# A change to a kernel

A Trainium2 kernel in Tile. Each change is traced through the code before it is run; then its result is given, and at the end why.

## The inputs

From the reference program:

~~~python
D_MODEL = 1024
BATCH = 1
SEQ = 512
DEPTH = 2
HEAD_DIM = 64
ROPE_THETA = 10000.0
EPS = 1e-6
NEG = -1e30
D_FF = 4 * D_MODEL
N_MEM = 256
MEM_HEADS = 4
NSA_HEADS = 12
NSA_KV_HEADS = 3
NSA_GQA = NSA_HEADS // NSA_KV_HEADS
CMP_BLOCK = 32
CMP_STRIDE = 16
CMP_HIDDEN = 256
SEL_BLOCK = 64
SEL_TOPK = 16
WINDOW = 512
NSA_Q_BLOCK = 32
SEL_FORCE = 1e9
DIL_PATTERNS = ((128, 1), (512, 4), (2048, 16))
N_DIL_GROUPS = 3
DIL_SLOTS = 8
DIL_Q_BLOCK = 64
N_A_LAYERS = DEPTH // 2
N_B_LAYERS = DEPTH - N_A_LAYERS
MEM_W = MEM_HEADS * HEAD_DIM
A_Q = NSA_HEADS * HEAD_DIM
A_KV = NSA_KV_HEADS * HEAD_DIM
A_GATES = 3 * NSA_HEADS
A_IN = A_Q + 6 * A_KV + MEM_W + A_GATES
A_OUT = A_Q + MEM_W
A_SPLITS = (A_Q, A_Q + A_KV, A_Q + 2 * A_KV, A_Q + 3 * A_KV, A_Q + 4 * A_KV, A_Q + 5 * A_KV, A_Q + 6 * A_KV, A_Q + 6 * A_KV + MEM_W)
B_Q = N_DIL_GROUPS * DIL_SLOTS * HEAD_DIM
B_IN = B_Q + MEM_W
B_OUT = DIL_SLOTS * HEAD_DIM + MEM_W
SHARED_KV = 2 * DIL_SLOTS * HEAD_DIM
~~~

The reference program's inputs, by name, type and shape:

~~~text
x: float32 [1, 512, 1024]
mem: float32 [1, 256, 1024]
attn_norm: float32 [2, 1024]
mlp_norm: float32 [2, 1024]
w_up: float32 [2, 1024, 4096]
w_down: float32 [2, 4096, 1024]
mem_norm: float32 [2, 1024]
w_mem_kv: float32 [2, 1024, 512]
mem_q_norm: float32 [2, 64]
mem_k_norm: float32 [2, 64]
a_w_in: float32 [1, 1024, 2212]
a_w_out: float32 [1, 1024, 1024]
a_q_norm: float32 [1, 64]
a_k_norm: float32 [1, 3, 64]
a_cmp_pos: float32 [1, 2, 32, 64]
a_cmp_w1: float32 [1, 2, 2048, 256]
a_cmp_b1: float32 [1, 2, 256]
a_cmp_w2: float32 [1, 2, 256, 64]
a_cmp_b2: float32 [1, 2, 64]
kv_norm: float32 [1024]
w_kv_shared: float32 [1024, 1024]
kv_k_norm: float32 [64]
b_w_in: float32 [1, 1024, 1792]
b_w_out: float32 [1, 768, 1024]
b_q_norm: float32 [1, 3, 64]
~~~

## The kernel

This version passes the check below. Parts that the changes do not touch are left out, as marked.

~~~python
from contextlib import ExitStack
import numpy as np
import concourse.bass as bass
import concourse.tile as tile
from concourse import mybir
F32 = mybir.dt.float32
F32R = mybir.dt.float32r
AF = mybir.ActivationFunctionType
ALU = mybir.AluOpType
AX = mybir.AxisListType
P = 128
D = 1024
S = 512
NB = 4
KT = 8
HD = 64
EPS = 1e-6
NMEM = 256
NEGM = -1e30
GV = ["attn0", "mlp0", "kv", "attn1", "mlp1", "mem0", "mem1"]
GR = ["aq", "mq0", "mq1", "bq0", "bq1", "bq2", "ak1", "ak2", "ak0", "mk0", "mk1", "kk", "b2k", "b2v"]
NQ, NK = 6, 12
KN = float(np.sqrt(0.5 / HD))
def bcast(ap, dim, n):
    a = [list(x) for x in ap.ap]
    a.insert(dim, [0, n])
    return bass.AP(tensor=ap.tensor, offset=ap.offset, ap=a)
def kpair(ki):
    return ki.rearrange("p t d -> p (t d)")
RA = (2.0, 1.16, 1.46, 1.96)
RB = (1.58, 1.85, 1.49, 2.4, 1.9)
RC = (6.5, 0.6, 0.7)
WK = 0.12
WB = (26, 1)
DX = 10
PA = 13
PM = (0, 0, 1, 1, 2, 3, 4, 6)
DELAY = 5
NY, NZ = 6, 2
NW = 11
END, WAIT = object(), object()
def drain(*gens):
    for g in gens:
        for _ in g:
            pass
def chain(*gens):
    for g in gens:
        yield from g
def weave(main, fill, ratio):
    due, fill = 0.0, iter(fill)
    for _ in main:
        due += ratio
        while due >= 1.0:
            due -= 1.0
            if next(fill, END) is END:
                due = -1e9
        yield
    yield from fill
class Work:
    def __init__(self):
        self.q, self.done = [], set()
    def add(self, gen, name=None, when=None):
        self.q.append(self.mark(self.after(when, gen) if when else gen, name))
    def mark(self, gen, name):
        yield from gen
        self.done.add(name)
    @staticmethod
    def after(when, gen):
        while not when():
            yield WAIT
        yield from gen
    def step(self):
        while self.q:
            r = next(self.q[0], END)
            if r is not END:
                return r
            self.q.pop(0)
        return END
    def need(self, name):
        while name not in self.done:
            assert self.step() not in (END, WAIT) or name in self.done
class Item:
    def __init__(self, front, back, args, seg, need=None):
        self.front, self.back, self.args, self.seg, self.need = front, back, args, seg, need
def paced(gen, n):
    while True:
        for _ in range(n):
            yield
        next(gen, None)
def attend(items, work, side, ratios, seen, lag=1):
    late, due = [], 0.0
    def tick(it):
        nonlocal due
        side.step()
        due += ratios[it.seg]
        while due >= 1.0:
            due -= 1.0
            if work.step() in (END, WAIT):
                due = 0.0
    def back(it):
        it.back(*it.args, it.res)
        tick(it)
    for it in items:
        if it.need:
            work.need(it.need)
        it.res = it.front(*it.args)
        seen.append(it.seg)
        tick(it)
        late.append(it)
        if len(late) > lag:
            back(late.pop(0))
    for it in late:
        back(it)
def spread(a, b, at, every):
    a = list(a)
    for i, x in enumerate(b):
        a.insert(at + i * (every + 1), x)
    return a
class K:
    def __init__(self, ctx, tc, ins, out):
        self.tc, self.nc, self.ins, self.out = tc, tc.nc, ins, out
        ps = lambda n, b: ctx.enter_context(tc.tile_pool(name=n, bufs=b, space=bass.MemoryType.PSUM))
        sb = lambda n, b: ctx.enter_context(tc.tile_pool(name=n, bufs=b))
        self.pacc, self.pS, self.pT, self.pO = ps("acc", 2), ps("ps", 3), ps("pt", 2), ps("po", 1)
        self.one = sb("one", 1)
        self.sb = sb("sb", 1)
        self.dram = ctx.enter_context(tc.tile_pool(name="dram", bufs=1, space=bass.MemoryType.DRAM))
        self.n = 0
        self.ev = 3
        self.staged = []
        self.sums, self.marks = {}, []
        self.adds, self.far = self.blocks(), 5
        self.lab = "s"
    BUFS = dict(
        act=12, st=3, w=4, qk=8, pt4=4, p2=6, raw=2, tmp=4, sq=1, rb=1, tq=2, qki=2, ki=2, x=8, r1=1, r2=1, r3=1, r4=2, r5=2, r6=3, r7=2, nm=6, su=5, cr=6, c1=2, c2=2, nb=4,
        cs=2, stt=4, vcb=1, ab=1,
    )
    def t(self, tag, shape, dt=F32):
        self.n += 1
        return self.sb.tile(shape, dt, name=f"{self.lab}_{tag}_{self.n}", tag=tag, bufs=self.BUFS[tag])
    def ps(self, pool, shape, dt=F32):
        self.n += 1
        return pool.tile(shape, dt, name=f"{self.lab}_{pool.name}_{self.n}", tag=pool.name)
    def c(self, name, shape, dt=F32):
        return self.one.tile(shape, dt, name=name)
    def marked(self, f):
        return lambda *a, **k: self.marks.append(f(*a, **k))
    def rsqrt(self, t, out, n):
        nc = self.nc
        p = t.shape[0]
        shp = list(t.shape)
        ln = self.t("r1", shp)
        y0 = self.t("r2", shp)
        a = self.t("r3", shp)
        nc.scalar.activation(ln, t, AF.Ln)
        nc.scalar.activation(y0, ln, AF.Exp, scale=-0.5)
        nc.vector.tensor_tensor(out=a, in0=y0, in1=y0, op=ALU.mult)
        nc.vector.scalar_tensor_tensor(out=a, in0=a, scalar=-0.5, in1=t, op0=ALU.mult, op1=ALU.mult)
        nc.vector.scalar_tensor_tensor(out=out, in0=a, scalar=1.5, in1=y0, op0=ALU.add, op1=ALU.mult)
    def wdma(self, src):
        st = self.t("st", [P, src.shape[-1]])
        self.nc.sync.dma_start(st, src)
        return st
    def wload(self, src, lo="v"):
        st = self.wdma(src)
        w = self.t("w", [P, 2, src.shape[-1]], F32R)
        self.wsplit(w, st, lo)
        return w
    def wsplit(self, w, st, lo):
        nc = self.nc
        nc.scalar.activation(w[:, 0], st, AF.Copy)
        e = nc.vector if lo == "v" else nc.gpsimd
        e.tensor_tensor(out=w[:, 1], in0=st, in1=w[:, 0], op=ALU.subtract)
    def mm3(self, ps, lh, rh, start, stop, again=False):
        mm = self.nc.tensor.matmul
        mm(ps, lh[0], rh[0], start=start, stop=False, skip_group_check=again)
        mm(ps, lh[0], rh[1], start=False, stop=False, skip_group_check=again)
        mm(ps, lh[1], rh[0], start=False, stop=stop, skip_group_check=again)
    def gcol(self, gname):
        return self.gv[:, GV.index(gname)]
    def grow(self, name, n=1):
        i = GR.index(name)
        return self.gr[:, i : i + n]
    def part(self, dst, src, g):
        nc = self.nc
        nc.scalar.activation(dst[:, 0], src, AF.Copy, scale=g)
        nc.vector.scalar_tensor_tensor(
            out=dst[:, 1], in0=src, scalar=g, in1=dst[:, 0], op0=ALU.mult, op1=ALU.subtract
        )
    def xg(self, x, gname):
        g = self.gcol(gname)
        out = []
        for k in range(KT):
            a = self.t("act", [P, 2, S], F32R)
            self.part(a, x[k], g[:, k : k + 1])
            out.append(a)
        return out
    def split(self, dst, src, hi="a"):
        nc = self.nc
        if hi == "a":
            nc.scalar.activation(dst[:, 0], src, AF.Copy)
        else:
            nc.vector.tensor_copy(dst[:, 0], src)
        nc.vector.tensor_tensor(out=dst[:, 1], in0=src, in1=dst[:, 0], op=ALU.subtract)
    def proj(self, xg, wsrc, n, evac, blocks=NB, per=2, stat=None, banks=None, pool=None, lo="v", fine=False, hook=None, order=None, delay=DELAY):
        ws = []
        if not stat:
            stat = lambda k, b: [xg[k][:, h, b * P : (b + 1) * P] for h in (0, 1)]
        def step(ps, k, b):
            w = ws[k // per]
            o = (k % per) * n
            self.mm3(ps, stat(k, b), [w[:, h, o : o + n] for h in (0, 1)], k == 0, k == KT - 1)
        late = []
        def tick(n=delay):
            for x in list(late):
                x[0] += 1
                if x[0] >= n:
                    late.remove(x)
                    x[1]()
        def out(b, ps):
            f = evac(b, ps)
            if f:
                late.append([0, f])
        if banks:
            banks = [self.ps(p, [P, n]) for p in banks]
            for k in range(KT):
                if hook:
                    hook(k)
                o = (k % per) * n
                if k % per == 0 and fine:
                    st = self.staged.pop(0) if self.staged else self.wdma(wsrc[k // per])
                    ws.append(self.t("w", [P, 2, per * n], F32R))
                elif k % per == 0:
                    ws.append(self.wload(wsrc[k // per], lo[len(ws) % len(lo)]))
                w = ws[-1]
                if fine:
                    self.wsplit(w[:, :, o : o + n], st[:, o : o + n], lo[k % len(lo)])
                for b in range(blocks):
                    self.mm3(banks[b], stat(k, b), [w[:, h, o : o + n] for h in (0, 1)], k == 0, k == KT - 1)
                yield
            for b in range(blocks):
                out(b, banks[b])
                yield
                tick(1)
        nw = KT // per
        order = order or range(blocks)
        for b in [] if banks else order:
            ps = None
            for k in range(KT):
                if b == order[0]:
                    while len(ws) < min(nw, k // per + 2):
                        ws.append(self.wload(wsrc[len(ws)], lo[len(ws) % len(lo)]))
                if ps is None:
                    ps = self.ps(pool[b] if isinstance(pool, list) else pool or self.pacc, [P, n])
                step(ps, k, b)
                yield
                tick()
            out(b, ps)
            yield
        while late:
            tick()
            yield
    def setup(self):
        nc, ins = self.nc, self.ins
        z = self.t("raw", [P, S], mybir.dt.bfloat16)
        nc.vector.memset(z, 0.0)
        ps = self.ps(self.pO, [P, S])
        for _ in range(NW):
# ... lines 269 to 286 left out
        def view(p, *shape):
            nonlocal o
            n = int(np.prod(shape))
            v = c0[0:p, o : o + n]
            o += n
            ax = " ".join("abc"[: len(shape)])
            return v.rearrange(f"p ({ax}) -> p {ax}", **dict(zip("abc", shape)))
# ... lines 294 to 301 left out
    def xpart(self, k):
        a = self.t("act", [P, 2, S], F32R)
        self.part(a, self.x[k], self.gcol("attn0")[:, k : k + 1])
        self.xg0.append(a)
    def constants_in(self, i):
        nc, src = self.nc, self.ins["gr"]
        g = bass.AP(tensor=src.tensor, offset=src.offset, ap=[[0, P], [1, len(GR) * HD]])
        for d, a in ((self.c0, self.ins["c0"]), (self.gr, g)):
            self.tc.add_manual_dep(
                nc.gpsimd.dma_start(d, a).ins, i.ins.name,
                mybir.DependencyInfo(mybir.DependencyClass.Sync, mybir.DependencyReason.DATA), reason="start of a transfer",
            )
# ... lines 314 to 329 left out
    def setup_b(self):
        nc = self.nc
        m = self.t("st", [P, 768])
        nc.sync.dma_start(m, self.ins["c1"])
        c1 = self.t("ab", [P, 768], F32R)
        nc.vector.tensor_copy(c1, m)
        self.bm0 = c1[:, 0:256]
        self.bm12 = c1[:, 256:512].rearrange("p (a b) -> p a b", a=2)
        self.sel = c1[0:8, 512:768].rearrange("p (a b) -> p a b", a=2)
    def square(self, m, x, e=None):
        nc = self.nc
        e = e or nc.gpsimd
        q = self.t("p2", [P, S])
        i = nc.scalar.activation(q, x, AF.Square)
        if m == 0:
            self.sq = self.t("raw", [P, S])
            e.tensor_copy(self.sq, q)
        else:
            e.tensor_tensor(out=self.sq, in0=self.sq, in1=q, op=ALU.add)
        return i
    def stats_cols(self):
        ps = self.ps(self.pO, [P, NB])
        self.sumsq(ps, self.sq, True, True)
        return self.meancols(ps)
    def rcols(self, ms, n=NB):
        nc = self.nc
        self.n += 1
        t = self.c(f"tc{self.n}", [P, n])
        r = self.c(f"rc{self.n}", [P, n])
        e = self.c(f"ec{self.n}", [P, n, 2])
        nc.vector.tensor_copy(t, ms)
        for j in range(2):
            nc.vector.tensor_scalar(out=e[:, :, j], in0=t, scalar1=EPS * HD**j, scalar2=None, op0=ALU.mult)
        self.rsqrt(t, r, n)
        return r, e
    def sumsq(self, ps, sq, first, last):
        n = ps.shape[1]
        for b in range(n):
            self.nc.tensor.matmul(
                ps[:, b : b + 1], sq[:, b * P : (b + 1) * P], self.on1, start=first and b == 0, stop=last and b == n - 1
            )
    def meancols(self, ps):
        n = ps.shape[1]
        t = self.t("r7", [P, n])
        self.nc.vector.tensor_scalar(out=t, in0=ps, scalar1=1.0 / D, scalar2=EPS, op0=ALU.mult, op1=ALU.add)
        return self.rcols(t, n)
    def normf(self, raw, nh, e):
        nc = self.nc
        p = raw.shape[0]
        sq = self.t("sq", [p, nh, HD])
# ... lines 380 to 390 left out
    def rope(self, G, cs, e=None):
        e = e or self.nc.gpsimd
        p, nh, _ = G.shape
        B = self.t("rb", [p, nh, HD])
        h4 = lambda a: a.rearrange("p h (t d) -> p h t d", t=2)
        cb = lambda j: bcast(bcast(cs[:, j, :], 1, 2), 1, nh)
        e.tensor_tensor(out=h4(B), in0=h4(G), in1=cb(1), op=ALU.mult)
        e.tensor_tensor(out=h4(G), in0=h4(G), in1=cb(0), op=ALU.mult)
        e.tensor_tensor(out=G[:, :, 0:32], in0=G[:, :, 0:32], in1=B[:, :, 32:64], op=ALU.subtract)
        e.tensor_tensor(out=G[:, :, 32:64], in0=G[:, :, 32:64], in1=B[:, :, 0:32], op=ALU.add)
    def mem_stats(self):
# ... lines 402 to 414 left out
        return self.meancols(ss)
    def mem_kv(self, l, res, banks=None):
        nc, ins = self.nc, self.ins
        g = self.gcol(f"mem{l}")
        tiles = []
        for j in range(2):
            st = self.t("st", [P, 4, NMEM])
            nc.sync.dma_start(st, ins["memT"][j])
            for jj in range(2):
                a = self.t("act", [P, 2, 2, NMEM], F32R)
                for q in range(2):
                    k = j * 4 + jj * 2 + q
                    self.part(a[:, :, q, :], st[:, jj * 2 + q, :], g[:, k : k + 1])
                tiles.append(a)
        r, e = self.ms
        yield
        if l:
            kf = [[self.t("tmp", [P, 256]) for _ in range(2)] for _ in range(2)]
        else:
            t = self.t("act", [P, 2, 2, 256])
            kf = [[t[:, b, w, :] for w in range(2)] for b in range(2)]
        def evac(b, ps):
            nc.scalar.activation(kf[b][1], ps[:, 256:512], AF.Copy, scale=r[:, b : b + 1])
            f = self.normf(ps[:, 0:256], 4, e[:, b])
            nc.vector.tensor_tensor(
                out=kf[b][0].rearrange("p (h d) -> p h d", d=HD),
                in0=ps[:, 0:256].rearrange("p (h d) -> p h d", d=HD), in1=bcast(f, 2, HD), op=ALU.mult,
            )
        stat = lambda k, b: [tiles[k // 2][:, h, k % 2, b * P : (b + 1) * P] for h in (0, 1)]
        yield from self.proj(None, ins["w_mem"][l], 512, evac, blocks=2, stat=stat, lo=("v", "gv")[l], banks=banks or [self.pacc] * 2)
        res.append(kf)
    def mem_q(self, l, xg, wsrc, e, res):
        nc = self.nc
        q4 = [self.t("qk", [P, 2, S], F32R) for _ in range(2)]
        gq = self.grow(f"mq{l}")
        def evac(b, ps):
            f = self.normf(ps, 4, e[:, b])
            G = self.t("tq", [P, 4, HD])
            nc.vector.tensor_tensor(
                out=G, in0=ps.rearrange("p (h d) -> p h d", d=HD), in1=bcast(gq[:, 0], 1, 4), op=ALU.mult
            )
            blk = slice(b * P, (b + 1) * P)
            return self.q_out(G, f, [q4[0][:, :, blk], q4[1][:, :, blk]])
        yield from self.proj(xg, wsrc, 256, evac, per=4, lo="gv")
        res.append(q4)
    def mem_keys(self, l, kf, res):
        nc = self.nc
        gk = self.grow(f"mk{l}")
        kk = [self.t("qk", [P, 4, NMEM], F32R) for _ in range(2)]
        res.append(kk)
        for b in range(2):
            kg = self.t("tq", [P, 4, HD])
            nc.gpsimd.tensor_tensor(
                out=kg, in0=kf[0][b][0].rearrange("p (h d) -> p h d", d=HD), in1=bcast(gk[:, 0], 1, 4), op=ALU.mult
            )
            ki = self.t("qki", [P, 4, 2, HD], F32R)
            self.hilo(ki, kg)
            yield
            pt = self.ps(self.pT, [P, 4, P])
            for h in range(4):
                nc.tensor.transpose(pt[:, h, :].bitcast(F32R), kpair(ki[:, h]), self.idr)
            self.keys_out(pt, *[kk[hl][:, :, b * P : (b + 1) * P] for hl in (0, 1)])
            yield
    def mem_items(self, kf, qm, kk, outs, seg, need):
        nc = self.nc
        def front(h, ih):
            Sp = self.ps(self.pS, [P, 2, NMEM])
            for ii in range(2):
                i = ih * 2 + ii
                for hl in (0, 1):
                    nc.tensor.matmul(
                        Sp[:, ii, :], qm[0][h // 2][:, h % 2, i * P : (i + 1) * P], kk[0][hl][:, h, :],
                        start=hl == 0, stop=hl == 1,
                    )
            p, sm = self.soft(Sp, 2, NMEM)
            c = self.t("cr", [P, 2])
            nc.vector.reciprocal(out=c, in_=sm)
            for ii in range(2):
                self.pscale(p[:, ii, :], c[:, ii : ii + 1])
            return p
        pT = {}
        def back(h, ih, p):
            if ih == 0:
                pT[h] = self.t("pt4", [P, 2, S])
            pt = self.ps(self.pT, [P, 2, 2, P])
            for kb in range(2):
                for ii in range(2):
                    nc.tensor.transpose(pt[:, kb, ii, :], p[:, ii, kb * P : (kb + 1) * P], self.idf)
            self.evT(pT[h][:, :, ih * 256 : (ih + 1) * 256].rearrange("p k (i q) -> p k i q", q=P), pt)
            if h % 2 == 0 or ih == 0:
                return
            O = self.ps(self.pO, [P, S])
            for kb in range(2):
                for hp in range(2):
                    hh = h - 1 + hp
                    nc.tensor.matmul(
                        O[hp * 64 : hp * 64 + 64, :], kf[0][kb][1][:, hh * HD : (hh + 1) * HD], pT[hh][:, kb, :],
                        start=kb == 0, stop=kb == 1,
                    )
            oT = self.t("act", [P, 2, S], F32R)
            self.split(oT, O)
            outs.append(oT)
        return [Item(front, back, (h, ih), seg, need) for h in range(4) for ih in range(2)]
    def hilo(self, ki, src):
        nc = self.nc
        nc.scalar.activation(ki[:, :, 0, :], src, AF.Copy)
        nc.vector.tensor_tensor(out=ki[:, :, 1, :], in0=src, in1=ki[:, :, 0, :], op=ALU.subtract)
    def keys_out(self, pt, d0, d1):
        nc = self.nc
        nc.vector.tensor_copy(d0, pt)
        nc.scalar.activation(d1[0:64], pt[64:128], AF.Copy)
        nc.scalar.activation(d1[64:128], pt[0:64], AF.Copy)
    def soft(self, Sp, nb, n):
        nc = self.nc
        nm = self.t("nm", [P, nb])
        sm = self.t("su", [P, nb])
        nc.vector.tensor_reduce(out=nm, in_=Sp, axis=AX.X, op=ALU.max, negate=True)
        p = self.t("p2", [P, nb, n])
        for b in range(nb):
            self.marked(nc.scalar.activation)(
                p[:, b, :], Sp[:, b, :], AF.Exp, bias=nm[:, b : b + 1], accum_out=sm[:, b : b + 1]
            )
        return p, sm
    def pscale(self, p, c):
        self.nc.gpsimd.tensor_scalar(out=p, in0=p, scalar1=c, scalar2=1.0, op0=ALU.mult, op1=ALU.mult)
    def evT(self, dst, src):
        self.n += 1
        if self.n % self.ev == 0:
            self.nc.vector.tensor_copy(dst, src)
        else:
            self.nc.scalar.activation(dst, src, AF.Copy)
    def q_out(self, t, f, dsts, keys=None, e=None):
        nc = self.nc
        nh, nq = t.shape[1], 2 * len(dsts)
        (e or nc.gpsimd).tensor_tensor(out=t, in0=t, in1=bcast(f, 2, HD), op=ALU.mult)
        qi = self.t("qki", [P, nh, 2, HD], F32R)
        self.hilo(qi, t)
        def transposes():
# ... lines 553 to 564 left out
                pt = self.ps(self.pT, [P, 2, P])
                for h in range(2):
                    nc.tensor.transpose(pt[:, h, :].bitcast(F32R), kpair(qi[:, nq + h]), self.idr)
                self.keys_out(pt, *keys)
        return transposes
    def layer_a(self):
        nc, ins = self.nc, self.ins
        xg = self.xg0
        ab = self.t("ab", [P, 768])
        gt = ab[:, 0:144].rearrange("p (b g) -> p b g", b=NB)
        KC = self.c("KC", [P, 3, 2, 32], F32R)
        vc = ab[0:96, 144:208]
        raw0, st = [], []
        def evac0(b, ps):
            t = self.t("x", [P, 420])
            nc.scalar.activation(t, ps, AF.Copy, scale=st[0][:, b : b + 1])
            raw0.append(t)
            ga = gt[:, b, :]
            nc.vector.tensor_scalar(out=ga, in0=t[:, 384:420], scalar1=-1.0, scalar2=80.0, op0=ALU.mult, op1=ALU.min)
            nc.scalar.activation(ga, ga, AF.Exp)
            nc.vector.tensor_scalar(out=ga, in0=ga, scalar1=1.0, scalar2=None, op0=ALU.add)
            nc.vector.reciprocal(out=ga, in_=ga)
        ga, kf, qm, kk, oT, om = [[] for _ in range(3)], [], [], [], [], []
        x0 = self.x
        def hook(k):
            if k + 1 < KT:
                self.xpart(k + 1)
            i = self.square(k, x0[k], nc.vector)
            if k == KT // 2:
                self.constants_in(i)
            if k == KT - 1:
                self.setup2()
                st.extend(self.stats_cols())
                self.ms = self.mem_stats()
        self.xpart(0)
        p0 = self.proj_a(
            0, xg, st, ga[0], banks=[self.pacc] * 2 + [self.pS] * 2, lo="v", fine=True, hook=hook
        )
        for _ in range(KT):
            next(p0)
        drain(weave(p0, self.proj(xg, ins["w_a0"], 420, evac0, lo="g", pool=[self.pS, self.pacc, self.pacc, self.pS]), RC[0]))
        e = st[1]
        hidden, finish = self.compress(raw0, KC, vc)
        cmp = dict(KC=KC, vc=vc)
        work, seen, self.kf1 = Work(), [], []
        comp = chain(hidden(0, self.pacc), weave(hidden(1, self.pacc), finish(0), RC[1]), finish(1))
        work.add(weave(comp, chain(self.mem_kv(0, kf)), RC[2]), "cmp")
        work.add(self.proj_a(1, xg, st, ga[1]), "g1")
        work.add(self.proj_a(2, xg, st, ga[2]), "g2", lambda: seen.count(0) == 20)
        work.add(self.mem_q(0, xg, ins["w_am"], e, qm), None, lambda: seen.count(1) == 20)
        work.add(self.mem_keys(0, kf, kk), "mem")
        work.add(self.mem_kv(1, self.kf1))
        work.add(self.outpart(oT, 0, 4, ins["w_ao"], ins["xT"], 0))
        L, C = zip(*[self.attn_a(g, ga[g], gt, cmp, oT) for g in range(3)])
        M = self.mem_items(kf, qm, kk, om, 3, "mem")
        items = spread(L[0], C[0], 8, 0) + spread(L[1], C[1], 1, 1) + spread(L[2], C[2], 1, 1) + M
        slow = Work()
        slow.add(paced(self.adds, PA), None, lambda: len(seen) >= 12)
        attend(items, work, slow, RA, seen)
        while work.step() is not END:
            pass
        drain(self.outpart(oT + om, 4, 8, ins["w_ao"], None, 4))
    def compress(self, raw0, KC, vc):
        nc, ins = self.nc, self.ins
        acc = {}
        def hidden(which, pool):
            kc2 = [self.t("x", [P, S]) for _ in range(3)]
            for j in range(which, which + 2):
                pt = self.ps(self.pT, [P, S])
                for b in range(NB):
                    nc.tensor.transpose(pt[:, b * P : (b + 1) * P], raw0[b][:, j * P : (j + 1) * P], self.idf)
                for hh in range(2):
                    h = 2 * j + hh
                    if h // 3 != which:
                        continue
                    src = pt[hh * 64 : hh * 64 + 64, :]
                    nc.vector.tensor_copy(kc2[h % 3][0:64, :], src)
                    nc.scalar.activation(kc2[h % 3][64:128, 0 : S - 1], src[:, 1:], AF.Copy)
                yield
            ps = acc[which] = self.ps(pool, [96, 256])
            ws = []
            for j in range(4):
                while len(ws) < min(4, j + 2):
                    ws.append(self.wload(ins["w_c1"][which, len(ws)]))
                tbf = self.t("tmp", [P, 4, 3, 32])
                nc.gpsimd.memset(tbf[:, :, :, 31:32], 0.0)
                pj = bcast(self.pos[:, which, 4 * j : 4 * j + 4], 2, 31)
                for g in range(3):
                    src = kc2[g][:, 8 * j :]
                    src = bass.AP(tensor=src.tensor, offset=src.offset, ap=[list(src.ap[0]), [2, 4], [16, 31]])
                    nc.gpsimd.tensor_tensor(out=tbf[:, :, g, 0:31], in0=src, in1=pj, op=ALU.add)
                tb = self.t("qki", [P, 2, 4, 96], F32R)
                self.split(tb, tbf.rearrange("p i g c -> p i (g c)"))
                for i in range(4):
                    self.mm3(
                        ps, [tb[:, h, i, :] for h in (0, 1)],
                        [ws[j][:, h, i * 256 : (i + 1) * 256] for h in (0, 1)],
                        j == 0 and i == 0, j == 3 and i == 3,
                    )
                    if i % 2:
                        yield
        def finish(which):
            ps = acc[which]
            b1 = self.t("tmp", [96, 256])
            src = ins["b_c1"]
            nc.gpsimd.dma_start(b1, bass.AP(tensor=src.tensor, offset=src.offset + 256 * which, ap=[[0, 96], [1, 256]]))
            u = self.t("raw", [96, 256])
            nc.vector.tensor_tensor(out=u, in0=ps, in1=b1, op=ALU.add)
            z = self.t("tmp", [96, 256])
            nc.scalar.activation(z, u, AF.Square)
            nc.vector.tensor_scalar(out=z, in0=z, scalar1=0.044715, scalar2=1.0, op0=ALU.mult, op1=ALU.add)
            nc.vector.tensor_tensor(out=z, in0=z, in1=u, op=ALU.mult)
            nc.vector.tensor_scalar(out=z, in0=z, scalar1=-50.0, scalar2=None, op0=ALU.max)
            nc.scalar.activation(z, z, AF.Exp, scale=-2.0 * float(np.sqrt(2.0 / np.pi)))
            nc.vector.tensor_scalar(out=z, in0=z, scalar1=1.0, scalar2=None, op0=ALU.add)
            nc.vector.reciprocal(out=z, in_=z)
            nc.vector.tensor_tensor(out=u, in0=u, in1=z, op=ALU.mult)
            yield
            yield
            pt = self.ps(self.pT, [P, 2, 96])
            for kt in range(2):
                nc.tensor.transpose(pt[:, kt, :], u[:, kt * P : (kt + 1) * P], self.idf[0:96, 0:96])
            gT = self.t("tmp", [P, 2, 2, 96], F32R)
            self.split(gT, pt)
            w2s = self.t("tmp", [P, 2, HD])
            nc.gpsimd.dma_start(w2s, ins["w_c2"][which])
            w2 = self.t("tmp", [P, 2, 2, HD], F32R)
            self.split(w2, w2s, "v")
            b2 = self.grow("b2v" if which else "b2k")[0:96, 0]
            yield
            if which == 0:
                ps = self.ps(self.pT, [96, HD])
                for kt in range(2):
                    self.mm3(ps, [gT[:, h, kt, :] for h in (0, 1)], [w2[:, h, kt, :] for h in (0, 1)], kt == 0, kt == 1)
                kr = self.t("tmp", [96, HD])
                nc.vector.tensor_tensor(out=kr, in0=ps, in1=b2, op=ALU.add)
                f = self.normf(kr, 1, self.eps[0:96, 0:2])
                G = self.t("tmp", [96, 1, HD])
                nc.vector.scalar_tensor_tensor(
                    out=G[:, 0], in0=kr, scalar=f, in1=self.grow("ak0")[0:96, 0], op0=ALU.mult, op1=ALU.mult
                )
                self.rope(G, self.csc)
                ki = self.t("ki", [96, 1, 2, HD], F32R)
                self.hilo(ki, G)
                yield
                yield
                pt = self.ps(self.pT, [P, 3, 32])
                nc.tensor.transpose(
                    pt.rearrange("p g c -> p (g c)").bitcast(F32R), kpair(ki[:, 0]), self.idr[0:96, 0:96]
                )
                self.keys_out(pt, KC[:, :, 0], KC[:, :, 1])
            else:
                ps = self.ps(self.pT, [96, HD])
                for kt in range(2):
                    self.mm3(ps, [gT[:, h, kt, :] for h in (0, 1)], [w2[:, h, kt, :] for h in (0, 1)], kt == 0, kt == 1)
                nc.vector.tensor_tensor(out=vc, in0=ps, in1=b2, op=ALU.add)
            yield
        return hidden, finish
    def proj_a(self, g, xg, st, res, pool=None, lo="v", banks=None, fine=False, hook=None):
        nc, ins = self.nc, self.ins
        q4 = [self.t("qk", [P, 2, S], F32R) for _ in range(2)]
        kk = [self.t("qk", [P, 2, S], F32R) for _ in range(2)]
        v = []
        gq, gk = self.grow("aq"), self.grow("ak1", 2)
        def evac(b, ps):
            if not v:
                v.append(self.t("x", [P, NB, 2, HD]))
            nc.scalar.activation(v[0][:, b].rearrange("p a d -> p (a d)"), ps[:, 384:512], AF.Copy, scale=st[0][:, b : b + 1])
            f = self.normf(ps[:, 0:384], 6, st[1][:, b])
            h6 = ps[:, 0:384].rearrange("p (h d) -> p h d", d=HD)
            t = self.t("tq", [P, 6, HD])
            nc.vector.tensor_tensor(out=t[:, 0:4], in0=h6[:, 0:4], in1=bcast(gq[:, 0], 1, 4), op=ALU.mult)
            nc.vector.tensor_tensor(out=t[:, 4:6], in0=h6[:, 4:6], in1=gk, op=ALU.mult)
            en = nc.vector if g == 0 and b % 2 == 0 else nc.gpsimd
            self.rope(t, self.cs[:, b], en)
            blk = slice(b * P, (b + 1) * P)
            return self.q_out(t, f, [q[:, :, blk] for q in q4], [k[:, :, blk] for k in kk], en)
        yield from self.proj(xg, ins["w_ag"][g], 512, evac, pool=pool, lo=lo, banks=banks, fine=fine, hook=hook)
        res.extend((q4, kk, v[0]))
    def cmp_scores(self, g, q4, cmp, gt):
        nc = self.nc
        KC, vc = cmp["KC"], cmp["vc"]
        VCB = self.t("vcb", [P, 2, P])
# ... lines 748 to 753 left out
        def front(i):
# ... lines 755 to 762 left out
            nc.vector.tensor_tensor(out=s, in0=Sc[:, :, 1], in1=s, op=ALU.add)
            m = self.t("c1", [P, 4])
            nc.vector.tensor_reduce(out=m, in_=s, axis=AX.X, op=ALU.max)
            nc.vector.tensor_tensor(out=s, in0=s, in1=bcast(m, 2, 32), op=ALU.subtract)
            nc.scalar.activation(s, s, AF.Exp)
            z = self.t("c2", [P, 4])
            nc.vector.tensor_reduce(out=z, in_=s, axis=AX.X, op=ALU.add)
            nc.vector.reciprocal(out=z, in_=z)
# ... lines 771 to 777 left out
        def back(i, s):
            pt = self.ps(self.pT, [P, P])
            nc.tensor.transpose(pt, s.rearrange("p h c -> p (h c)"), self.idf)
            self.evT(pcT[:, i * P : (i + 1) * P], pt)
        return VCB, pcT, front, back
    def cmp_out(self, O, pr, VCB, pcT, oT):
        self.nc.tensor.matmul(O, VCB[:, pr, :], pcT, start=False, stop=True)
        o = self.t("act", [P, 2, S], F32R)
        self.split(o, O)
        oT.append(o)
    def attn_a(self, g, ga, gt, cmp, out):
        nc = self.nc
        st, cs, Os = {}, [], []
        def cfront(i):
            if not cs:
                cs.extend(self.cmp_scores(g, ga[0], cmp, gt))
            return cs[2](i)
        def cback(i, s):
            cs[3](i, s)
            if i == NB - 1:
                cs.append(True)
                close()
        def close():
            while Os and len(cs) > 4:
                self.cmp_out(*Os.pop(0), *cs[0:2], out)
# ... lines 803 to 842 left out
        def back(pr, half, hp, ii, p):
# ... lines 844 to 867 left out
            O = st["O"]
# ... lines 869 to 887 left out
    def outpart(self, oT, k0, k1, wsrc, xsrc, w0, wide=1):
        nc = self.nc
        nk = k1 - k0
        while len(oT) < k1:
            yield WAIT
        oT = oT[k0:k1]
        for m0 in range(0, KT, wide):
            ms = range(m0, min(m0 + wide, KT))
            w, ps = {}, {}
            def step(m, k):
                self.mm3(
                    ps[m], [w[m][:, h, k * P : (k + 1) * P] for h in (0, 1)], [oT[k][:, h, :] for h in (0, 1)],
                    k == 0, k == nk - 1,
                )
            for m in ms:
                c = slice(w0 * P, (w0 + nk) * P)
                w[m] = self.wload(wsrc[m][:, c], "gv"[m % 2])
                ps[m] = self.ps(self.pacc if xsrc is not None else self.pS, [P, S])
                for k in range(nk - 1):
                    step(m, k)
                    yield
            for m in ms:
                step(m, nk - 1)
                yield
                if xsrc is not None:
                    xo = self.t("st", [P, S])
                    nc.sync.dma_start(xo, xsrc[m])
                    self.x[m] = self.t("x", [P, S])
                else:
                    xo = self.x[m]
                nc.vector.tensor_tensor(out=self.x[m], in0=ps[m], in1=xo, op=ALU.add)
    def behind(self, i):
        self.tc.add_manual_dep(
            i.ins, self.marks[-self.far].ins.name, mybir.DependencyInfo(mybir.DependencyClass.Sync, mybir.DependencyReason.DATA),
            reason="start of a transfer",
        )
    def blocks(self):
        for l in range(2):
            for q in range(4):
                b = [self.ins["w_db"][l, q, i].rearrange("h p c -> (h p) c") for i in range(4)]
                t = [self.dram.tile([2 * P, D], F32, name=f"sum{l}{q}_{i}") for i in range(4)]
                for o, i in ((0, 0), (1, 1), (2, 3), (3, 2)):
                    self.behind(self.nc.scalar.dma_start(t[o], b[i]))
                    yield
                for o, x in ((0, b[1]), (1, b[3]), (2, t[0]), (3, t[2])):
                    self.behind(self.nc.gpsimd.dma_start(t[o], x, accum_op=ALU.add, max_dma_last_dim=4096))
                    if o == 3:
                        self.sums[l, q] = t
                    yield
    def combos(self, u1, u2, a1):
        nc = self.nc
        H = S // 2
# ... lines 940 to 951 left out
    def gained(self, dst, m, h, gname):
        H = S // 2
        self.part(dst[:, :, h * H : h * H + H], self.xh[h][m // 2][:, m % 2], self.gcol(gname)[:, m : m + 1])
    def mlp(self, l):
        nc, ins = self.nc, self.ins
        H = S // 2
        x = self.x
        self.far = 1
        xg = self.xg(x, f"mlp{l}")
        xn = [self.t("pt4", [P, D]) for _ in range(NB)]
        G = None
        if l == 0:
            self.xd = self.dram.tile([KT, P, S], F32, name="xd")
# ... lines 965 to 967 left out
        def turn(b, h):
            pt = self.ps(self.pT, [P, 4, P])
            for i in range(4):
                nc.tensor.transpose(pt[:, i, :], x[4 * h + i][:, b * P : (b + 1) * P], self.idf)
            nc.scalar.activation(xn[b][:, h * 512 : (h + 1) * 512], pt.rearrange("p a b -> p (a b)"), AF.Copy)
        def inverse():
            for k in range(KT):
                self.square(k, x[k])
            ps = self.ps(self.pO, [P, NB])
            self.sumsq(ps, self.sq, True, True)
            r, n = [self.c(f"{n}{l}", [P, NB]) for n in ("r2", "n2")]
            nc.vector.tensor_scalar(out=r, in0=ps, scalar1=1.0 / D, scalar2=EPS, op0=ALU.mult, op1=ALU.add)
            nc.vector.reciprocal(out=r, in_=r)
            nc.vector.tensor_scalar(out=n, in0=r, scalar1=-1.0, scalar2=None, op0=ALU.mult)
            return r, n
        def done(rows, cols):
            for u in range(2):
                b = 2 * rows + u
                c = xn[b][:, cols * 512 : (cols + 1) * 512]
                if l:
                    nc.sync.dma_start(self.out[b][:, cols * 512 : (cols + 1) * 512], c)
                else:
                    nc.scalar.activation(self.t("p2", [P, 512]), c, AF.Square, accum_out=ss[:, cols, b : b + 1])
# ... lines 991 to 1012 left out
        def columns_end(rows):
            c = slice(2 * rows, 2 * rows + 2)
            t = self.t("r7", [P, 2])
            nc.vector.tensor_tensor(out=t, in0=ss[:, 0, c], in1=ss[:, 1, c], op=ALU.add)
            nc.vector.tensor_scalar(out=t, in0=t, scalar1=1.0 / D, scalar2=EPS, op0=ALU.mult, op1=ALU.add)
            for j in range(2):
                nc.vector.tensor_scalar(
                    out=self.rt[1][:, c, j], in0=t, scalar1=EPS * HD**j, scalar2=None, op0=ALU.mult
                )
            self.rsqrt(t, self.rt[0][:, c], 2)
        for q in range(4):
            a, A12, A4 = [None] * 8, [], []
            for n in range(8):
# ... lines 1026 to 1050 left out
                for _ in range(PM.count(n)):
                    next(self.adds, None)
            def product(banks, stat, wsrc, again=False, split=False):
                w = []
                for h, u in ((0, 0), (1, 0), (0, 1), (1, 1)) if split else ((0, 0), (0, 1), (1, 0), (1, 1)):
                    if len(w) == h:
                        w.append(self.wload(wsrc[h]))
                    for i in range(2):
                        k = 2 * h + i
                        self.mm3(
                            banks[u], [z[:, u * P : (u + 1) * P] for z in stat(k)],
                            [w[h][:, z, i * 512 : (i + 1) * 512] for z in (0, 1)],
                            k == 0 and not again, k == 3, again,
                        )
# ... lines 1065 to 1068 left out
            B = [ins["w_db"][l, q, i] for i in range(4)]
            while (l, q) not in self.sums:
                next(self.adds)
            T = [t.rearrange("(h p) c -> h p c", h=2) for t in self.sums[l, q]]
            two = lambda pool: [self.ps(pool, [P, S]) for _ in range(2)]
            def into(src, rows, cols, neg=False):
                for u in range(2):
                    b = 2 * rows + u
                    o = xn[b][:, cols * 512 : (cols + 1) * 512]
                    self.marked(nc.vector.scalar_tensor_tensor)(
                        out=o, in0=src[u], scalar=(nr if neg else r)[:, b : b + 1], in1=o, op0=ALU.mult, op1=ALU.add
                    )
            add = lambda o, y: nc.vector.tensor_tensor(out=o, in0=y, in1=o, op=ALU.add)
            last = q == 3
            X, Z = two(self.pacc), two(self.pS)
            product(X, blk(0, 0), B[0])
            if q == 0:
                G = [self.t("raw", [P, S]) for _ in range(2)]
# ... lines 1087 to 1093 left out
            Y = two(self.pT)
# ... lines 1095 to 1105 left out
            V = two(self.pT)
# ... lines 1107 to 1128 left out
    def layer_b(self):
# ... lines 1130 to 1132 left out
        st = self.rt
        xk = self.xk
        xd = self.xd
        vd = self.dram.tile([S, 512], F32, name="vd")
        def evac_v(b, ps):
            t = self.t("raw", [P, 512])
            nc.scalar.activation(t, ps, AF.Copy, scale=st[0][:, b : b + 1])
            nc.gpsimd.dma_start(vd[b * P : (b + 1) * P, :], t)
# ... lines 1141 to 1157 left out
        xg = [self.t("act", [P, 2, S], F32R) for _ in range(KT)]
# ... lines 1159 to 1164 left out
        work, side, seen = Work(), Work(), []
# ... lines 1166 to 1172 left out
        for i, _ in enumerate(first):
# ... lines 1174 to 1183 left out
    def perm(self, ap):
        return ap.rearrange("p (u r) -> p r u", r=4)
    def proj_b(self, sp, xg, e, res, pool=None, delay=DELAY):
        nc, ins = self.nc, self.ins
        q4 = [self.t("qk", [P, 2, S], F32R) for _ in range(3)]
        gq = self.grow("bq0", 3)
        def evac(b, ps):
            f = self.normf(ps, 6, e[:, b])
            t = self.t("tq", [P, 6, HD])
            nc.vector.tensor_tensor(
                out=t.rearrange("p (g s) d -> p g s d", s=2), in0=ps.rearrange("p (g s d) -> p g s d", s=2, d=HD),
                in1=bcast(gq, 2, 2), op=ALU.mult,
            )
            self.rope(t, self.cs[:, b])
            def permuted(q):
                d = q.rearrange("p s (r u) -> p s r u", r=4)[:, :, :, 32 * b : 32 * b + 32]
                return lambda pt: nc.scalar.activation(d, pt.rearrange("p s (u r) -> p s r u", r=4), AF.Copy)
            return self.q_out(t, f, [q4[0][:, :, b * P : (b + 1) * P], permuted(q4[1]), permuted(q4[2])])
# ... lines 1202 to 1230 left out
    def attn_b(self, sp, q4, kv, oT, side):
# ... lines 1232 to 1289 left out
        def back(s, w, ih, p):
# ... lines 1291 to 1301 left out
            if ih == 0:
                t1[s] = self.t("pt4", [P, NB, P])
            pt = self.ps(self.pT, [P, 2, P])
            for j in range(2):
# ... lines 1306 to 1310 left out
        def close0():
            vn = kv[1]
            O = self.ps(self.pO, [P, S])
            for j in (0, 2, 1, 3):
                n = min(2, NB - j) * P
                for s in range(2):
# ... lines 1317 to 1319 left out
                    )
            a = self.t("raw", [P, S])
            nc.scalar.activation(a.rearrange("p (r u) -> p r u", r=4), self.perm(O), AF.Copy)
            acc.append(a)
        def close1():
            vp = kv[2]
            O = self.ps(self.pO, [P, S])
            for r in range(4):
                for s in range(2):
                    nc.tensor.matmul(
                        O[s * 64 : s * 64 + 64, r * P : (r + 1) * P], vp[:, r, s * HD : (s + 1) * HD], t1[s][:, r, :],
                        start=True, stop=True,
                    )
            side.add(self.norm_b(st0, st1, acc[0], O, oT))
        order = [(s, w, ih) for w in range(2) for s in range(2) for ih in range(2)]
        return [Item(front, back, a, sp, sp or None) for a in order]
    def norm_b(self, st0, st1, acc, O1, oT):
        nc = self.nc
        pt = self.ps(self.pT, [4, S])
        for b in range(NB):
            nc.tensor.transpose(pt[:, b * P : (b + 1) * P], st0[:, b, :], self.idf)
        row = self.t("p2", [4, S])
        nc.vector.tensor_copy(row.rearrange("p (r u) -> p r u", r=4), self.perm(pt))
        yield
# ... lines 1344 to 1348 left out
        yield
        m = self.t("nb", [P, NB, 2])
        nc.vector.tensor_tensor(out=m, in0=s0[:, :, 0:2], in1=st1[:, :, 0:2], op=ALU.min)
        ee = self.t("nb", [P, 2, NB, 2])
        nc.vector.tensor_tensor(out=ee[:, 0], in0=m, in1=s0[:, :, 0:2], op=ALU.subtract)
        nc.vector.tensor_tensor(out=ee[:, 1], in0=m, in1=st1[:, :, 0:2], op=ALU.subtract)
        nc.scalar.activation(ee, ee, AF.Exp)
        z = self.t("nb", [P, 2, NB, 2])
        nc.vector.tensor_tensor(out=z[:, 0], in0=ee[:, 0], in1=s0[:, :, 2:4], op=ALU.mult)
        nc.vector.tensor_tensor(out=z[:, 1], in0=ee[:, 1], in1=st1[:, :, 2:4], op=ALU.mult)
        nc.vector.tensor_tensor(out=m, in0=z[:, 0], in1=z[:, 1], op=ALU.add)
        nc.vector.reciprocal(out=m, in_=m)
        cc = self.t("nb", [P, NB, 2, 2])
        for w_ in range(2):
            nc.vector.tensor_tensor(out=cc[:, :, w_, :], in0=ee[:, w_], in1=m, op=ALU.mult)
        ch = self.t("nb", [P, NB, 2, 4], F32R)
        self.split(ch.rearrange("p r t c -> p t r c"), cc.rearrange("p r w s -> p r (w s)"), "v")
        for _ in range(NY):
            yield
        pt = self.ps(self.pT, [8, S])
        for r_ in range(NB):
            nc.tensor.transpose(
                pt[:, r_ * P : (r_ + 1) * P].bitcast(F32R), ch[:, r_].rearrange("p t c -> p (t c)"), self.idr
            )
        rows = self.t("p2", [8, S], F32R)
        nc.vector.tensor_copy(rows, pt)
        for _ in range(NZ):
            yield
        pc = self.ps(self.pT, [P, S])
        nc.tensor.matmul(pc, self.sel[:, 1, :], rows, start=True, stop=True)
        cb = self.t("p2", [P, S])
        nc.scalar.activation(cb, pc, AF.Copy)
        nc.vector.tensor_tensor(out=cb, in0=O1, in1=cb, op=ALU.mult)
# ... lines 1382 to 1384 left out
        nc.gpsimd.tensor_tensor(out=acc, in0=acc, in1=cb, op=ALU.add)
        o = self.t("act", [P, 2, S], F32R)
        ap = acc.rearrange("p (r u) -> p u r", r=4)
        nat = lambda a: a.rearrange("p (u r) -> p u r", r=4)
# ... lines 1389 to 1392 left out
def build(tc, ins, out):
    with ExitStack() as ctx:
        k = K(ctx, tc, ins, out)
        nc = tc.nc
        k.setup()
        k.layer_a()
        k.mlp(0)
        k.layer_b()
        k.mlp(1)
def constants():
# ... lines 1403 to 1408 left out
    def cs(pos):
        ang = (pos.astype(np.float32)[:, None] * inv[None, :]).astype(np.float32).astype(np.float64)
        return np.stack([np.cos(ang), np.sin(ang)], axis=1).astype(np.float32)
    csc = np.zeros((P, 64), np.float32)
    csc[:96] = np.tile(cs(np.arange(32) * 16 + 31), (3, 1, 1)).reshape(96, 64)
# ... lines 1414 to 1429 left out
def layout(inp):
    a = {k: np.asarray(v) for k, v in inp.items()}
    o = {}
    ca = np.ascontiguousarray
    x = a["x"][0]
    o["xT"] = ca(x.T).reshape(KT, P, S)
    mem = a["mem"][0]
    o["memT"] = ca(mem.T.reshape(2, 4, P, NMEM).transpose(0, 2, 1, 3))
    gv = [a["attn_norm"][0], a["mlp_norm"][0], a["kv_norm"], a["attn_norm"][1], a["mlp_norm"][1],
          a["mem_norm"][0], a["mem_norm"][1]]
    o["gv"] = ca(np.stack(gv).reshape(len(GV), KT, P).transpose(2, 0, 1))
    gr = [a["a_q_norm"][0], a["mem_q_norm"][0], a["mem_q_norm"][1],
          a["b_q_norm"][0, 0], a["b_q_norm"][0, 1], a["b_q_norm"][0, 2],
          a["a_k_norm"][0, 1], a["a_k_norm"][0, 2], a["a_k_norm"][0, 0], a["mem_k_norm"][0], a["mem_k_norm"][1],
          a["kv_k_norm"], a["a_cmp_b2"][0, 0], a["a_cmp_b2"][0, 1]]
    o["gr"] = ca(np.stack(gr))
    def ktiles(w, per):
        k, n = w.shape
        return ca(w.reshape(k // P // per, per, P, n).transpose(0, 2, 1, 3)).reshape(k // P // per, P, per * n)
    def mtiles(w):
        k, m = w.shape
        return ca(w.reshape(k // P, P, m // P, P).transpose(2, 1, 0, 3)).reshape(m // P, P, k)
    wa = a["a_w_in"][0]
    q, kc, vc, ks, vs, kw, vw, qm, gl = np.split(wa, np.cumsum([768, 192, 192, 192, 192, 192, 192, 256])[:], axis=1)
    o["w_a0"] = ktiles(np.concatenate([kc, vc, gl], axis=1), 2)
    h = lambda w, g: w[:, g * HD : (g + 1) * HD]
    o["w_ag"] = np.stack([
        ktiles(np.concatenate([q[:, g * 256 : (g + 1) * 256], h(ks, g), h(kw, g), h(vs, g), h(vw, g)], axis=1), 2)
        for g in range(3)
    ])
    o["w_am"] = ktiles(qm, 4)
    o["w_ao"] = mtiles(a["a_w_out"][0])
    o["w_mem"] = np.stack([ktiles(a["w_mem_kv"][l], 2) for l in range(2)])
    o["w_c1"] = np.stack([ktiles(a["a_cmp_w1"][0, i], 4) for i in range(2)])
    o["b_c1"] = ca(a["a_cmp_b1"][0])
    o["w_c2"] = ca(a["a_cmp_w2"][0].reshape(2, 2, P, HD).transpose(0, 2, 1, 3))
    c, o["c1"] = constants()
    pos = a["a_cmp_pos"][0].reshape(2, 16, P).transpose(2, 0, 1).reshape(P, 32)
    o["c0"] = np.concatenate([c["ident"], c["cs"], c["ccm"], c["cm"], c["csc"], pos, c["zc"]], axis=1)
    wk = a["w_kv_shared"]
    o["w_kv"] = np.stack([ktiles(wk[:, :512], 2), ktiles(wk[:, 512:], 2)])
    wb = a["b_w_in"][0]
    wq = wb[:, :1536].reshape(D, 3, 4, 2, HD)
    o["w_bq"] = np.stack([ktiles(ca(wq[:, :, s]).reshape(D, 384), 2) for s in range(4)])
    o["w_bm"] = ktiles(ca(wb[:, 1536:]), 4)
    o["w_bo"] = mtiles(a["b_w_out"][0])
    o["w_up"] = np.stack([mtiles(a["w_up"][l]) for l in range(2)])
    o["w_db"] = ca(
        a["w_down"].reshape(2, 4, 2, 2, 2, P, 2, 512).transpose(0, 1, 2, 6, 3, 5, 4, 7)
    ).reshape(2, 4, 4, 2, P, D)
    return {k: ca(v) for k, v in o.items()}
def kernel(**inputs):
    import concourse.bacc as bacc
    from concourse.bass_utils import run_bass_kernel_spmd
    arrays = layout(inputs)
    nc = bacc.Bacc("TRN2", target_bir_lowering=False, num_devices=1)
    ins = {
        k: nc.dram_tensor(f"in_{k}_dram", v.shape, mybir.dt.from_np(v.dtype), kind="ExternalInput").ap()
        for k, v in arrays.items()
    }
    out = nc.dram_tensor("out_0_dram", (NB, P, D), F32, kind="ExternalOutput").ap()
    with tile.TileContext(nc, schedule_with_timeline_sim=True) as tc:
        build(tc, ins, out)
    r = run_bass_kernel_spmd(nc, [{f"in_{k}_dram": v for k, v in arrays.items()}], core_ids=[0])
    y = np.asarray(r.results[0]["out_0_dram"])
    return y.reshape(1, S, D)
~~~

## The check

Each version is built for the chip and then run in the instruction-level simulator with its race detector on. The run must end, and the outputs must be finite and agree with the reference within bounds. A version can fail by a data race, a semaphore race, a deadlock, NaN or inf, wrong values, a read of memory that it has not written, or a refusal by the build. The simulator fills memory that was never written with NaN and refuses most reads of bytes that still belong to an earlier tile. Tile gives a tile its slot at its first write; tiles of one tag take their slots in the order in which the code first writes them, while other ready work may be reordered; a deadlock over slots is found when the kernel is built.

## Change 1, to the kernel above

~~~diff
--- before.py
+++ after.py
@@ -38,6 +38,7 @@
 DELAY = 5
 NY, NZ = 6, 2
 NW = 11
+NG = 18
 END, WAIT = object(), object()
 def drain(*gens):
     for g in gens:
@@ -132,7 +133,7 @@
         self.adds, self.far = self.blocks(), 5
         self.lab = "s"
     BUFS = dict(
-        act=12, st=3, w=4, qk=8, pt4=4, p2=6, raw=2, tmp=4, sq=1, rb=1, tq=2, qki=2, ki=2, x=8, r1=1, r2=1, r3=1, r4=2, r5=2, r6=3, r7=2, nm=6, su=5, cr=6, c1=2, c2=2, nb=4,
+        act=12, st=3, w=4, qk=8, pt4=4, p2=6, raw=2, tmp=4, sq=1, rb=1, tq=2, qki=2, ki=2, x=10, r1=1, r2=1, r3=1, r4=2, r5=2, r6=3, r7=2, nm=6, su=5, cr=6, c1=2, c2=2, nb=4,
         cs=2, stt=4, vcb=1, ab=1,
     )
     def t(self, tag, shape, dt=F32):
@@ -608,8 +609,11 @@
         cmp = dict(KC=KC, vc=vc)
         work, seen, self.kf1 = Work(), [], []
         comp = chain(hidden(0, self.pacc), weave(hidden(1, self.pacc), finish(0), RC[1]), finish(1))
+        g1 = self.proj_a(1, xg, st, ga[1])
+        for _ in range(NG):
+            next(g1)
         work.add(weave(comp, chain(self.mem_kv(0, kf)), RC[2]), "cmp")
-        work.add(self.proj_a(1, xg, st, ga[1]), "g1")
+        work.add(g1, "g1")
         work.add(self.proj_a(2, xg, st, ga[2]), "g2", lambda: seen.count(0) == 20)
         work.add(self.mem_q(0, xg, ins["w_am"], e, qm), None, lambda: seen.count(1) == 20)
         work.add(self.mem_keys(0, kf, kk), "mem")
@@ -1482,7 +1486,7 @@
     import concourse.bacc as bacc
     from concourse.bass_utils import run_bass_kernel_spmd
     arrays = layout(inputs)
-    nc = bacc.Bacc("TRN2", target_bir_lowering=False, num_devices=1)
+    nc = bacc.Bacc("TRN2", target_bir_lowering=False, num_devices=1, dynamic_dma_scratch_size=8192)
     ins = {
         k: nc.dram_tensor(f"in_{k}_dram", v.shape, mybir.dt.from_np(v.dtype), kind="ExternalInput").ap()
         for k, v in arrays.items()
~~~

### Trace

1. The hunks in order.
- `NG = 18`: a new constant.
- `BUFS`: tag `x` goes from 8 to 10 slots of [128, 512] fp32, 2 KiB each, so +4096 B per partition.
- `layer_a`: `g1 = self.proj_a(1, xg, st, ga[1])` is advanced 18 steps before `comp`. This touches, among others, tags `qk`, `w`, `st`, `x`, `tq` and pool `pacc` (2 banks).
- `work.add(g1, "g1")` queues the rest behind "cmp".
- `Bacc(..., dynamic_dma_scratch_size=8192)`: the descriptor scratch.

2. What 18 steps emit. No `banks` and no `pool` are passed, so `ps` comes from `self.pacc`. `nw = 8 // 2 = 4`.
- Block 0, k=0 loads ws[0] and ws[1]; k=2 loads ws[2]; k=4 loads ws[3]. These are four `w` tiles, W0 to W3.
- Steps 1–8 are the matmuls of b=0. Step 9 follows `out(0, ps)`. Steps 10–17 are b=1, and step 18 follows `out(1, ps)`.
- The delayed transposes of b=0 fire at the fifth `tick()` within b=1; those of b=1 stay in `late`.
- Blocks 2 and 3 are not emitted yet. Each does `w = ws[k // per]` for k=0..7 and so reads W0 to W3.

3. PSUM. Both `pacc` tiles of g1 have their readers in `evac` (the activation, `normf`, two `tensor_tensor`) emitted by step 18. `q_out` receives `t` and `f`, not `ps`. `hidden(0, self.pacc)` can therefore take a bank once those readers finish.

4. Tag `w`, `w=4`. Can `comp` obtain a slot? `attend` begins with `work.need` or `work.step()`, and `step` always takes `self.q[0]`, the "cmp" weave, until it ends. Inside it, `hidden(0)` runs `ws.append(self.wload(ins["w_c1"][which, len(ws)]))`, and `wload` calls `self.t("w", ...)` and writes it in `wsplit`. This tile, W4, comes after W0–W3 in write order. All four slots are held until the matmuls of g1 blocks 2 and 3 have read them. Those are emitted after all of "cmp": 4 + 4 weight tiles for the two `hidden` calls and 4 for `mem_kv(0)`.

5. Tile may reorder ready work, so can blocks 2 and 3 run ahead and free W0–W3? Their inputs `xg` and W0–W3 are ready. Their output is `self.ps(... self.pacc, [P, n])`, with tag `acc`. Tiles of one tag are first written in code order.
- The code writes `acc[0] = self.ps(pool, [96, 256])` earlier, in `self.mm3(ps, [tb...], [ws[j][:, h, ...]], j == 0 and i == 0, ...)`.
- The first matmul of that `mm3` reads `rh[0]`, which is W4.
- `acc[1]` and the two `[self.pacc] * 2` banks of `mem_kv(0)` are also first written earlier, and they too read new `w` tiles.

The chain closes on itself. W4's write needs a free slot. A slot frees only after block 3 reads it. Block 2's first write to its `acc` tile follows the first write of `acc[0]`. That write reads W4.

6. Is any slot released early? W0 serves k=0,1 of every block, so its last reader is block 3, k=1; the other three are read later still. Tag `w` is not enlarged by the diff, and the four slots are exactly W0–W3. The Trainium skill's page PSUM also states that matmuls start and complete in program order, so no run-time overtaking would help. The cycle holds on every schedule.

7. Tag `x`. `x0` (allocated in the left-out `setup`, tag unseen) is last read by `xpart` and `square` in the hook, before `g1` starts; live at this point are four `raw0` tiles, `v` of group 0, the new `v` of group 1, and three `kc2` per `hidden`. That is 4 + 2 + 3 = 9, and 12 with the second `kc2` set before releases. The first `kc2` set is released when `hidden(0)` has read it, so 10 slots look sufficient apart from step 5.

8. Tag `qk`, 8 slots. Group 0 holds 4 and group 1 now holds 4 from its first transposes. `compress` and `mem_kv` as printed allocate no `qk`, so the count stays at 8.

9. Space. The Trainium skill's page SBUF gives the descriptor scratch as 16 KiB. A value of 8192 would free 8192 B against 4096 B added. The total cannot be formed, since `setup` is left out. The keyword's handling by the builder is not printed. An overflow of a smaller ring by the GpSimd DMAs in `blocks` is possible.

10. New reads. `st[0]`, `st[1]`, `self.cs` and `xg` are written in the hook of `p0`, which is drained before `g1` starts. `ga[1]` is filled by `res.extend` when g1 ends, still before "g1" is marked done. Apart from `cfront`, the parts of `attn_a` that use it are left out.

11. Weighing. The slot cycle between tag `w` and tag `acc` of steps 4–6 follows from printed lines and the stated write order, and it is met at build time. It ranks above a possible space or keyword refusal and above any descriptor-ring trouble. The forecast is a deadlock found when the kernel is built.

Verdict before the run: it deadlocks (chance of passing: 4 in 100).

### Result

The version deadlocked.

~~~text
DeadlockException: Deadlock detected!
Tile s_vcb_477_2034 (needed by I-2035, InstMemset from kernel.py::752) is waiting for a slot of tag 'vcb' of pool 'sb' (bufs=1); all of that tag's slots are held by s_vcb_323_1481.
Tile s_w_172_874 (needed by I-875, InstActivation from kernel.py::172) is waiting for a slot of tag 'w' of pool 'sb' (bufs=4); all of that tag's slots are held by s_w_123_668, s_w_125_673, s_w_128_685, s_w_130_696.
Tile s_st_185_921 (needed by I-922, InstDMACopy from kernel.py::163) is waiting for a slot of tag 'st' of pool 'sb' (bufs=3); all of that tag's slots are held by s_st_171_872, s_st_173_877, s_st_180_899.
Tile s_qki_188_931 (needed by I-932, InstActivation from kernel.py::202) is waiting for a slot of tag 'qki' of pool 'sb' (bufs=2); all of that tag's slots are held by s_qki_148_795, s_qki_176_887.
Tile s_p2_297_1392 (needed by I-1394, InstActivation from kernel.py::148) is waiting for a slot of tag 'p2' of pool 'sb' (bufs=6); all of that tag's slots are held by s_p2_209_1053, s_p2_236_1165, s_p2_237_1166, s_p2_276_1319, s_p2_277_1320, s_p2_296_1391.
If the tiles on a line above must be live at the same time, raise bufs= for their tag or give some of them another tag.
  line 1495, in kernel: with tile.TileContext(nc, schedule_with_timeline_sim=True) as tc:
~~~

## Trying a fix

Steps 4 to 6 found this: s_w_123, s_w_125, s_w_128 and s_w_130 are W0–W3, and the waiting s_w_172 is W4. NG = 18 parks g1 between blocks. NG = 41 (4 × 9 steps, 5 ticks) emits all four blocks and their late transposes, also freeing qki.

~~~diff
--- before.py
+++ after.py
@@ -39,5 +39,5 @@
 NY, NZ = 6, 2
 NW = 11
-NG = 18
+NG = 41
 END, WAIT = object(), object()
 def drain(*gens):
~~~

Every reader of W0–W3 now precedes the weights and acc tiles of compress in code order, so the slots free without it. Step 41 is the last yield, leaving only res.extend for the queue. Tag x needs 4 + 2 + 3 = 9 of 10 slots for the first kc2 set, and the second waits for its readers. Tag qk stays at 8. The space total and the halved descriptor scratch remain the risks, since neither can be formed from printed lines. Chance of passing: 80 in 100.

The patched version passed the check.

The check passed, so the cycle of tags `w` and `acc` is gone. The patch cures it: `proj_a(1)` still starts before "cmp", now whole. It gives up the parked remainder, since "g1" holds no instruction left to interleave. Raising `w`, which no run tried, would cost 8 KiB per partition a slot. No run tested `x=10` or the halved scratch alone, and the patched version was not run on a chip.

## Why change 1 failed

The check's rule decides the case: tiles of one tag are first written in code order. It bars blocks 2 and 3 from overtaking `hidden(0)`, whatever else is ready. The message does not name this link; it follows from the code.

In the kernel before the change, `proj_a(1)` started only after "cmp" ended. Every reader of the "cmp" weights therefore came in the code before `proj_a(1)` asked for a `w` slot.

On a chip. The build stops while the instructions are being ordered, so no program exists and nothing reaches a chip.

The trace in hindsight. Steps 4 to 6 decided it and hold; step 10 misplaces `xg[0]`, which `self.xpart(0)` writes before `p0` is made, not in its hook. Step 4 is loose on one point: `attend` runs the `front` of an item without `need` before its first `work.step()`; the order of the tiles in the cycle does not depend on it.

Step 9's doubts on space, the keyword and the descriptor ring are settled for the check, since the patched version keeps those lines and passed.

Step 7, and with it the count for `x` in the fix, rested in part on the left-out `setup`; step 10 rested on left-out parts of `attn_a` and on the left-out lines that make `self.cs`. The message lists no wait on `x` or `qk`. The trace did not count `qki`, where block 1's tile stays held until its delayed transposes.

To carry over. When a generator is advanced part-way and other work is queued before its remainder, list the tiles it still holds per tag against `bufs`. Then check whether the remainder's new tiles come, in their tag's write order, after a tile whose first write waits, directly or through other tiles, for one of the held slots.
